# A change to a kernel

A Trainium2 kernel in Tile for eight cores. Each change is traced through the code before it is run; then its result is given, and at the end why.

## The inputs

From the reference program:

~~~python
D_MODEL = 1024
BATCH = 1
SEQ = 256
DEPTH = 2
GLA_HEADS = 4
GLA_VW = D_MODEL // 2
GLA_DV = GLA_VW // GLA_HEADS
GLA_KW = GLA_VW // 2
GLA_DK = GLA_KW // GLA_HEADS
GLA_LORA = 16
GLA_TAU = 16.0
GLA_CHUNK = 64
RWKV_W = D_MODEL - GLA_VW
RWKV_HEAD = 64
RWKV_HEADS = RWKV_W // RWKV_HEAD
RWKV_W_LORA = 32
RWKV_A_LORA = 32
RWKV_G_LORA = 96
RWKV_LNX_EPS = 64e-5
ATT_HEADS = 8
ATT_HEAD = D_MODEL // ATT_HEADS
IDX_HEADS = 8
IDX_DIM = 64
TOPK_MAX = 256
Q_BLOCK = 128
ROPE_THETA = 10000.0
NEG = -1e30
PEER_HEADS = 8
PEER_DKEY = 128
PEER_NKEYS = 128
PEER_N_EXPERTS = PEER_NKEYS * PEER_NKEYS
PEER_TOPK = 16
PEER_TOKEN_BLOCK = 128
DN_ALPHA = (2 * DEPTH) ** 0.25
DN_BETA = (8 * DEPTH) ** -0.25
LN_EPS = 1e-5
N_EVEN = (DEPTH + 1) // 2
N_ODD = DEPTH // 2
GLA_SPLITS = (GLA_KW, GLA_KW, GLA_VW, GLA_VW, GLA_LORA)
RWKV_SPLITS = (RWKV_W, RWKV_W, RWKV_W, RWKV_W_LORA, RWKV_A_LORA, RWKV_G_LORA)
GLA_IN = sum(GLA_SPLITS)
RWKV_IN = sum(RWKV_SPLITS)
F32 = jnp.float32
~~~

The reference program's inputs, by name, type and shape, before any split over the cores:

~~~text
x: bfloat16 [1, 256, 1024]
even_w_in: bfloat16 [1, 1024, 3248]
gla_a_w2: bfloat16 [1, 16, 256]
gla_a_b: bfloat16 [1, 256]
gla_norm_g: bfloat16 [1, 128]
rwkv_mu: bfloat16 [1, 1696]
rwkv_w0: bfloat16 [1, 512]
rwkv_w2: bfloat16 [1, 32, 512]
rwkv_a0: bfloat16 [1, 512]
rwkv_a2: bfloat16 [1, 32, 512]
rwkv_g2: bfloat16 [1, 96, 512]
rwkv_k_k: bfloat16 [1, 512]
rwkv_k_a: bfloat16 [1, 512]
rwkv_r_k: bfloat16 [1, 8, 64]
rwkv_lnx_g: bfloat16 [1, 512]
rwkv_lnx_b: bfloat16 [1, 512]
even_w_out: bfloat16 [1, 1024, 1024]
odd_w_in: bfloat16 [1, 1024, 1864]
odd_w_out: bfloat16 [1, 1024, 1024]
mix_ln_g: bfloat16 [2, 1024]
mix_ln_b: bfloat16 [2, 1024]
peer_w_q: bfloat16 [2, 1024, 1024]
peer_sub_keys: bfloat16 [2, 8, 2, 128, 64]
peer_u: bfloat16 [2, 16384, 1024]
peer_v: bfloat16 [2, 16384, 1024]
ffn_ln_g: bfloat16 [2, 1024]
ffn_ln_b: bfloat16 [2, 1024]
~~~

## The kernel

This version passes the check below. Parts that the changes do not touch are left out, as marked.

~~~python
import numpy as np
import ml_dtypes
from concourse import mybir
import concourse.bass as bass
from concourse.kernels.custom_comms.mesh import (
    tile_mesh_alltoall_device, tile_mesh_allgather_device, tile_mesh_reducescatter_device)
F32 = mybir.dt.float32
BF = mybir.dt.bfloat16
U32 = mybir.dt.uint32
OP = mybir.AluOpType
AF = mybir.ActivationFunctionType
AX = mybir.AxisListType
ALL8 = ("core_a", "core_b", "hbm")
G8 = [list(range(8))]
ALPHA = float(4 ** 0.25)
LN_EPS = 1e-5
LNX_EPS = 64e-5
BIG = 1e30
BLOCKS = ((0, 2, 16), (2, 8, 5), (8, 16, 1))
NC = sum((a1 - a0) * nb for a0, a1, nb in BLOCKS)
def input_shard_spec():
    return {
        "rwkv_w0": (None, ALL8), "rwkv_a0": (None, ALL8), "rwkv_k_k": (None, ALL8),
        "rwkv_k_a": (None, ALL8), "rwkv_lnx_g": (None, ALL8), "rwkv_lnx_b": (None, ALL8),
        "rwkv_r_k": (None, ALL8, None),
        "rwkv_w2": (None, None, ALL8), "rwkv_a2": (None, None, ALL8), "rwkv_g2": (None, None, ALL8),
        "gla_a_w2": (None, None, ("core_a", "core_b")), "gla_a_b": (None, ("core_a", "core_b")),
        "gla_norm_g": (None, "hbm"),
        "peer_u": (None, ALL8, None), "peer_v": (None, ALL8, None),
    }
# ... lines 31 to 80 left out
    code = np.array([16 * a + b for a0, a1, nb in BLOCKS for a in range(a0, a1) for b in range(nb)])
# ... lines 82 to 86 left out
def kernel(tc, ins, outs, dbg=None):
# ... lines 88 to 95 left out
    def D(name, ap):
        if dbg is not None and name in dbg:
            sp.dma_start(out=dbg[name], in_=ap)
    from contextlib import ExitStack
    with ExitStack() as es:
        es.enter_context(nc.allow_low_precision("bf16 operands")) if hasattr(nc, "allow_low_precision") else None
        cp = es.enter_context(tc.sbuf_pool(name="cp", bufs=1))
        psA = es.enter_context(tc.psum_pool(name="psA", bufs=4))
        psB = es.enter_context(tc.psum_pool(name="psB", bufs=4))
        def pA(shape, dt=F32):
            return psA.tile(shape, dt, name="pa", tag="A")
        def pB(shape, dt=F32):
            return psB.tile(shape, dt, name="pb", tag="B")
        cb = cp.tile([128, cb_np.shape[1]], BF, name="cb")
        cf = cp.tile([128, cf_np.shape[1]], F32, name="cf")
        apid = s.partition_id()
        def C(k, p0=0, p1=128):
            o, n = off[k]
            return cb[p0:p1, o:o + n]
        wpool = es.enter_context(tc.sbuf_pool(name="wp", bufs=1))
        xp = es.enter_context(tc.sbuf_pool(name="xp", bufs=1))
        agp = es.enter_context(tc.sbuf_pool(name="ag", bufs=1))
        mp = tc.sbuf_pool(name="mx0", bufs=1)
        m0 = mp.__enter__()
        w0pool = m0
        xT = w0pool.tile([128, 8, 256], BF, name="xT")
        win = w0pool.tile([128, 8, 688], BF, name="win")
        sp.dma_start_transpose(out=xT[:], in_=ins["x"][0])
        W = ins["even_w_in"][0].rearrange("(k p) c -> p k c", p=128)
# ... lines 125 to 138 left out
        tiny = cp.tile([1, 2], F32, name="tiny")
        v.memset(tiny[:], 0.0)
        s.activation(out=tiny[:, 1:2], in_=tiny[:, 0:1], func=AF.Tanh)
        pb = cp.tile([128, 16], BF, name="pb")
        v.memset(pb[:], 0.0)
        lw = cp.tile([128, 2, 64], BF, name="lw")
# ... lines 145 to 158 left out
        pf = cp.tile([128, 16], F32, name="pf")
        om = cp.tile([128, 5], F32, name="om")
        hb = cp.tile([128, 4], F32, name="hb")
# ... lines 162 to 165 left out
        EC = float(np.exp(-0.5) * 0.5)
        scl = cp.tile([128, 2], F32, name="scl")
# ... lines 168 to 171 left out
        ecst = cp.tile([128, 16], F32, name="ecst")
        v.memset(ecst[:], float(np.e))
        epst = cp.tile([128, 3], F32, name="epst")
        v.memset(epst[:], 0.0)
        v.memset(epst[:, 1:2], LN_EPS * 1024 / 4)
        mh = cp.tile([128, 2], F32, name="mh")
        v.memset(mh[:], -0.5)
        onesb = cp.tile([128, 64], BF, name="onesb")
        v.memset(onesb[:], 1.0)
        onesf = cp.tile([128, 128], F32, name="onesf")
# ... lines 182 to 192 left out
        xo = cp.tile([128, 256], BF, name="xo")
        ropet = cp.tile([128, 512], F32, name="ropet")
        ropei = cp.tile([128, 2, 32], F32, name="ropei")
        wo0 = wpool.tile([128, 8, 1024], BF, name="wo0", tag="wo")
        UT = [None, None]
        VV = [None, None]
        wq = [None, None]
        skr = [None, None]
        mark = [g.tensor_copy]
        def load_u(L, qs=range(4), after=None):
            UT[L] = UT[L] or {}
            for q in qs:
                rs = {1: (0, 256), 11: (0,), 12: (256,)}.get(q, (0,))
                q = 1 if q > 3 else q
                for r in rs:
                    n = 256 if q == 1 else 512
                    t = wpool.tile([128, 8, n], BF, name=f"UT{L}{q}{r}", tag=f"UT{q}{r}")
                    if after is not None:
# ... lines 211 to 214 left out
        def load_v(L, qs=range(4), after=None, part=(0, 4)):
            VV[L] = VV[L] or {}
            for q in qs:
                if q not in VV[L]:
                    VV[L][q] = wpool.tile([128, 4, 1024], BF, name=f"VV{L}{q}", tag=f"VV{q}")
                t = VV[L][q]
                e0, e1 = part
                if after is not None:
                    mark[0](out=t[0:1, e0, 0:1], in_=after)
                sp.dma_start(out=t[:, e0:e1], in_=ins["peer_v"][L][q * 512 + 128 * e0:q * 512 + 128 * e1, :].rearrange("(e p) d -> p e d", p=128))
        def load_sk(L, after=None):
            skr[L] = wpool.tile([128, 8, 2, 64], BF, name=f"sk{L}", tag="sk")
            for c in range(2):
                if after is not None:
                    mark[0](out=skr[L][0:1, 0, c, 0:1], in_=after)
                sp.dma_start(out=skr[L][:, :, c, :], in_=ins["peer_sub_keys"][L].rearrange("h c n d -> c n h d")[c])
        def load_wq(L, after=None, k0=0, k1=8):
            wq[L] = wq[L] or wpool.tile([128, 8, 1024], BF, name=f"wq{L}", tag="wq")
            if after is not None:
                mark[0](out=wq[L][0:1, k0, 0:1], in_=after)
            sp.dma_start(out=wq[L][:, k0:k1, :], in_=ins["peer_w_q"][L].rearrange("(k p) c -> p k c", p=128)[:, k0:k1, :])
        def prep_keys(L):
            pk = pB([128, 8, 128], BF)
            for h in range(8):
                pe.transpose(pk[:, h, :], skr[L][:, h].rearrange("n c d -> n (c d)"), ident)
            KT = wpool.tile([128, 8, 128], BF, name=f"KT{L}", tag="KT")
            s.copy(out=KT[:], in_=pk[:])
            KTs.append(KT)
        lnp = cp.tile([128, 4, 512], BF, name="lnp")
        def load_ln(l, after=None):
            for j, nm in enumerate(("mix_ln_g", "mix_ln_b", "ffn_ln_g", "ffn_ln_b")):
                if after is not None:
                    mark[0](out=lnp[0:1, j, l * 256:l * 256 + 1], in_=after)
                sp.dma_start(out=lnp[:, j, l * 256:(l + 1) * 256], in_=ins[nm][l].rearrange("(q c) -> q c", q=4).unsqueeze(1).to_broadcast([4, 32, 256]))
# ... lines 249 to 255 left out
        load_ln(0)
        load_sk(0)
        load_u(0, (0, 1))
        load_wq(0, None, 0, 4)
        caus = wpool.tile([64, 2, 128], F32, name="caus")
        wod = wpool.tile([128, 8, 384], BF, name="wod")
        wki = wpool.tile([128, 8, 136], BF, name="wki")
        WO = ins["odd_w_in"][0].rearrange("(k p) c -> p k c", p=128)
        def load_wod(after, j):
            lo, n = 128 * j, 128
            src = WO[:, :, bass.ds(pid * 128, 128)] if j == 0 else WO[:, :, 896 + 128 * j:1024 + 128 * j]
            if after is not None:
                mark[0](out=wod[0:1, 0, lo:lo + 1], in_=after)
            sp.dma_start(out=wod[:, :, lo:lo + n], in_=src)
        def load_index(after):
            mark[0](out=wqi[0:1, 0, 0:1], in_=after)
            sp.dma_start(out=wqi[:], in_=WO[:, :, 1280:1792])
        def load_ki(after):
            if after is not None:
                mark[0](out=wki[0:1, 0, 64:65], in_=after)
            sp.dma_start(out=wki[:, :, 64:136], in_=WO[:, :, 1792:1864])
        def load_misc(after):
            mark[0](out=ropet[0:1, 0:1], in_=after)
            sp.dma_start(out=ropet[:], in_=rp_d[:, :])
            mark[0](out=ropei[0:1, 0, 0:1], in_=after)
            sp.dma_start(out=ropei[:].rearrange("p a t -> p (a t)"), in_=ri_d[bass.ds(pid * 128, 128), :])
        def load_caus(after):
            mark[0](out=caus[0:1, 0, 0:1], in_=after)
            cs = ca_d.rearrange("(a s l) w (c n) -> s c a l w n", a=2, s=8, c=2)
            for c in range(2):
                sp.dma_start(out=caus[32 * c:32 * c + 32], in_=cs[bass.ds(pid, 1), c].rearrange("s a l w n -> (s a) l w n"))
        ident = C("ident")
        iotI = cp.tile([128, 128, 8], BF, name="iotI")
        iotB = cp.tile([128, 16, 32], BF, name="iotB")
# ... lines 290 to 292 left out
        qbd = cp.tile([128, 2, 8, 2, 16], BF, name="qbd")
        v.memset(qbd[:], 0.0)
        wsb = cp.tile([128, 256], BF, name="wsb")
        v.memset(wsb[:], 0.0)
        def warm(n):
            for i in range(2 * n):
                pw = pB([128, 256])
                pe.matmul(pw[:], lhsT=wsb[:, 0:128], rhs=wsb[:], start=True, stop=True)
        def tick():
            pw = pB([128, 2])
            pe.matmul(pw[:], lhsT=wsb[:, 0:128], rhs=wsb[:, 0:2], start=True, stop=True)
            return pw[0:1, 0:1]
        def T(shape, dt, name):
            return m0.tile(shape, dt, name=name)
        ms = es.enter_context(ExitStack())
        ET = mybir.EngineType
        ms.enter_context(tc.manual_schedule(engines={ET.PE, ET.Activation, ET.DVE, ET.Pool}))
        def proj(c0, m):
            ps = pB([128, 256])
            for k in range(8):
                pe.matmul(ps[0:m, :], lhsT=win[:, k, c0:c0 + m], rhs=xT[:, k, :], start=(k == 0), stop=(k == 7))
            return ps
        def shifted(ps, m, i, nm):
            o = T([128, 256], F32, nm)
            s.activation(out=o[0:m, :], in_=ps[0:m, :], func=AF.Copy, scale=om[0:m, i:i + 1])
            v.scalar_tensor_tensor(out=o[0:m, 1:256], in0=ps[0:m, 0:255], scalar=pf[0:m, i:i + 1], in1=o[0:m, 1:256], op0=OP.mult, op1=OP.add)
            return o
        v3 = lambda ap: ap.rearrange("p (n t) -> p n t", n=2)
        warm(9)
        def proj_to(ps, c0, m):
            for k in range(8):
                pe.matmul(ps[0:m, :], lhsT=win[:, k, c0:c0 + m], rhs=xT[:, k, :], start=(k == 0), stop=(k == 7))
            return ps
        def shift_a(ps, m, i, nm):
            o = T([128, 256], F32, nm)
            s.activation(out=o[0:m, :], in_=ps[0:m, :], func=AF.Copy, scale=om[0:m, i:i + 1])
            return o
        def shift_b(o, ps, m, i):
            v.scalar_tensor_tensor(out=o[0:m, 1:256], in0=ps[0:m, 0:255], scalar=pf[0:m, i:i + 1], in1=o[0:m, 1:256], op0=OP.mult, op1=OP.add)
# ... lines 332 to 336 left out
        KK = shift_a(KKp, 128, 1, "KK")
# ... lines 338 to 346 left out
        LD = T([128, 256], F32, "LD")
# ... lines 348 to 356 left out
        GL = shift_a(GLp, 112, 4, "GL")
        RQp = proj_to(pB([128, 256]), 0, 128)
        rn = T([128, 2], F32, "rn")
        CU = T([128, 2, 129], F32, "CU")
        v.memset(CU[:, :, 0:1], 0.0)
        mid = T([128, 2, 2], F32, "mid")
        EP = T([128, 2, 129], F32, "EP")
        EN = T([128, 2, 129], F32, "EN")
        def decay(p0):
            h = slice(p0, p0 + 64)
            for n in range(2):
                v.tensor_tensor_scan(out=CU[h, n, 1:129], data0=onesf[h], data1=LD[h, n * 128:(n + 1) * 128], initial=0.0, op0=OP.mult, op1=OP.add)
            if p0 == 0:
                v.tensor_scalar(out=rn[:], in0=pss[:], scalar1=1e-24, scalar2=None, op0=OP.max)
                g.tensor_tensor(out=rn[:], in0=rn[:], in1=mh[:], op=OP.pow)
            v.tensor_scalar(out=mid[h, 0, :], in0=CU[h, :, 64], scalar1=scl[h, 1:2], scalar2=None, op0=OP.mult)
            v.tensor_scalar(out=mid[h, 1, :], in0=CU[h, :, 64], scalar1=scl[h, 0:1], scalar2=None, op0=OP.mult)
        def decay_exp(p0, *ns):
            h = slice(p0, p0 + 64)
            for n in ns:
                s.activation(out=EN[h, n, :], in_=CU[h, n, :], func=AF.Exp, scale=scl[h, 1:2], bias=mid[h, 1, n:n + 1])
                s.activation(out=EP[h, n, :], in_=CU[h, n, :], func=AF.Exp, scale=scl[h, 0:1], bias=mid[h, 0, n:n + 1])
# ... lines 379 to 405 left out
        RQ = shift_a(RQp, 128, 0, "RQ")
        kkn = T([64, 256], F32, "kkn")
        v.tensor_tensor(out=v3(kkn[:]), in0=v3(kkr[:]), in1=psr[:], op=OP.mult)
        AR = T([128, 2, 2, 128], BF, "AR")
        BK = T([128, 2, 2, 128], BF, "BK")
        v.scalar_tensor_tensor(out=AR[0:64, :, 0, :], in0=v3(kkn[:]), scalar=-1.0, in1=EP[0:64, :, 0:128], op0=OP.mult, op1=OP.mult)
        v.tensor_tensor(out=BK[0:64, :, 0, :], in0=v3(ka[:]), in1=v3(kkn[:]), op=OP.mult)
        VG = shift_a(VGp, 128, 2, "VG")
# ... lines 414 to 420 left out
        NL = T([128, 2, 2, 128], BF, "NL0")
        v.tensor_tensor(out=NL[:], in0=psL[:], in1=C("nl16").rearrange("p (a t) -> p a t", a=2).unsqueeze(2).to_broadcast([128, 2, 2, 128]), op=OP.mult)
        Lf = T([128, 2, 128], BF, "Lf")
        YX = T([128, 2, 2, 128], BF, "YX0")
        v.tensor_tensor(out=YX[:], in0=NL[:], in1=ident.unsqueeze(1).unsqueeze(1).to_broadcast([128, 2, 2, 128]), op=OP.add)
        esc = T([128, 1], F32, "esc")
        NR = T([128, 2, 3, 128], BF, "NR")
        AG = T([128, 2, 128], BF, "AG")
        m3 = lambda k: C("m2").rearrange("p (a b) -> p a b", a=2)[:, k]
        Vb = T([64, 256], BF, "Vb")
        LM = [T([128, 2, 128], BF, "LM" + k) for k in ("l16", "l32", "l64")]
# ... lines 432 to 437 left out
        def gla_v(n):
            for k in range(8):
                pe.matmul(psv[:, n, :], lhsT=xT[:, k, n * 128:(n + 1) * 128], rhs=win[:, k, 560:688], start=(k == 0), stop=(k == 7))
        def pair():
            return [pA([128, 2, 128]) for _ in range(2)]
        def nl_step(NL):
            ps = pair()
            for n in range(2):
                pe.matmul(ps[n][:, 0, :], lhsT=NL[:, 1, n, :], rhs=NL[:, 0, n, :], start=True, stop=True)
                pe.matmul(ps[n][:, 1, :], lhsT=NL[:, 0, n, :], rhs=NL[:, 1, n, :], start=True, stop=True)
            return ps
        def evac2(ps, it, eng):
            o = T([128, 2, 2, 128], BF, f"NL{it}")
            for n in range(2):
                eng[n](out=o[:, :, n], in_=ps[n][:])
            return o
        def yx_mm(NL, YX):
            ps = pair()
            for n in range(2):
                pe.matmul(ps[n][:, 0, :], lhsT=NL[:, 1, n, :], rhs=YX[:, 0, n, :], start=True, stop=True)
                pe.matmul(ps[n][:, 1, :], lhsT=NL[:, 0, n, :], rhs=YX[:, 1, n, :], start=True, stop=True)
            return ps
        def yx_add(ps, YX, it):
            o = T([128, 2, 2, 128], BF, f"YX{it}")
            for n in range(2):
                v.tensor_tensor(out=o[:, :, n], in0=ps[n][:], in1=YX[:, :, n], op=OP.add)
            return o
        def f_nr(n):
            ps = pB([128, 3, 128])
            pe.matmul(ps[:, 0:2, :], lhsT=BK[0:64, n, 1, :], rhs=AR[0:64, n, :, :], start=True, stop=True)
            pe.matmul(ps[:, 2, :], lhsT=BK[0:64, n, 0, :], rhs=AR[0:64, n, 1, :], start=True, stop=True)
            v.tensor_tensor(out=NR[:, n, 0], in0=ps[:, 0], in1=m3(0), op=OP.mult)
            v.tensor_tensor(out=NR[:, n, 1:3], in0=ps[:, 1:3], in1=m3(1).unsqueeze(1).to_broadcast([128, 2, 128]), op=OP.mult)
        ps = nl_step(NL)
        s.copy(out=Lf[:], in_=psL[:, 1])
# ... lines 473 to 477 left out
        py = yx_mm(NL1, YX)
        NL2 = evac2(ps, 2, (s.copy, s.copy))
        YX = yx_add(py, YX, 1)
# ... lines 481 to 483 left out
        py = yx_mm(NL2, YX)
        NL3 = evac2(ps, 3, (s.copy, s.copy))
        YX = yx_add(py, YX, 2)
        py = yx_mm(NL3, YX)
# ... lines 488 to 493 left out
        YX = yx_add(py, YX, 3)
        decay(64)
        g.tensor_copy(out=pf[:, 9:13], in_=pb[:, 9:13])
        def f_a():
            gla_v(1)
            decay_exp(64, 0)
            f_nr(0)
            s.copy(out=gv[:], in_=psv[:])
# ... lines 502 to 523 left out
        def f_z():
            pz = pB([128, 64])
            pe.matmul(pz[:], lhsT=NR[:, 0, 0, :], rhs=tok[:, 192:256], start=True, stop=True)
            Z = T([128, 64], BF, "Z0")
            v.tensor_copy(out=Z[:], in_=pz[:])
            st["Z0"] = Z
        gtok = T([128, 64], BF, "gtok")
        def gla_a():
            psA2 = pB([128, 2, 128])
            for n in range(2):
                pe.matmul(psA2[:, n, :], lhsT=BK[64:128, n, 1, :], rhs=AR[64:128, n, 1, :], start=True, stop=True)
            st["psA2"] = psA2
            pgt = pB([128, 64], BF)
            pe.transpose(pgt[:], BK[64:128, 0, 1, :], ident[64:128, 64:128])
            s.copy(out=gtok[:], in_=pgt[:])
        def gla_g():
            v.tensor_tensor(out=AG[:], in0=st["psA2"][:], in1=m3(1).unsqueeze(1).to_broadcast([128, 2, 128]), op=OP.mult)
        def f_c():
            gla_a()
            psk = pB([64, 256])
            pe.matmul(psk[:], lhsT=onesb[0:64, :], rhs=st["rk"][:], start=True, stop=True)
            return psk
# ... lines 546 to 548 left out
        for li in range(3):
# ... lines 550 to 552 left out
            TT = T([128, 2, 128], BF, f"TT{li}")
            s.copy(out=TT[:, 0], in_=ps[0][:])
            (v.tensor_copy if li == 2 else s.copy)(out=TT[:, 1], in_=ps[1][:])
            if li == 2:
                f_z()
            ps = pair()
            na = 2 if li < 2 else 1
            YX2 = T([128, 2, 2, 128], BF, f"YY{li}")
            for n in range(2):
# ... lines 562 to 565 left out
            YX = YX2
# ... lines 567 to 575 left out
        SG = T([128, 128], BF, "SG")
# ... lines 577 to 580 left out
        def stats(n, yo):
            bs = T([128, 6], F32, f"bs{n}")
            v.bn_stats(out=bs[:], in_=yo[:])
            v.bn_aggr(out=mvs[n][:], in_=bs[:])
            v.tensor_scalar(out=mvs[n][:, 1:2], in0=mvs[n][:, 1:2], scalar1=LNX_EPS, scalar2=None, op0=OP.add)
            g.tensor_tensor(out=mvs[n][:, 1:2], in0=mvs[n][:, 1:2], in1=mh[:, 0:1], op=OP.pow)
        def norm(n, yo):
            v.tensor_scalar(out=yn[:, n, :], in0=yo[:], scalar1=mvs[n][:, 0:1], scalar2=mvs[n][:, 1:2], op0=OP.subtract, op1=OP.mult)
        psTs = {}
        def turn(n):
            psTs[n] = pB([64, 128], BF)
            pe.transpose(psTs[n][:], yn[:, n, :], ident)
        def finish_a(n):
            v.scalar_tensor_tensor(out=yrs[:, n, :], in0=psTs[n][:], scalar=pf[0:64, 10:11], in1=bv[:, n * 128:(n + 1) * 128], op0=OP.mult, op1=OP.add)
        def finish_b(n):
            v.scalar_tensor_tensor(out=cv[0:64, n], in0=g8(yrs[:, n, :]), scalar=pf[0:64, 11:12], in1=g8(gate[:, n * 128:(n + 1) * 128]), op0=OP.add, op1=OP.mult)
        def gla_b():
            psS = pB([128, 128])
            pe.matmul(psS[64:128, :], lhsT=gtok[:], rhs=gv[:, 0, :], start=True, stop=True)
            s.activation(out=SG[64:128], in_=psS[64:128], func=AF.Copy, scale=esc[64:128])
        def gla_c():
            oG = [pB([128, 128]) for _ in range(2)]
            pe.matmul(oG[0][:], lhsT=AG[:, 0, :], rhs=gv[:, 0, :], start=True, stop=True)
            pe.matmul(oG[1][:], lhsT=AG[:, 1, :], rhs=gv[:, 1, :], start=True, stop=False)
            pe.matmul(oG[1][:], lhsT=AR[64:128, 1, 1, :], rhs=SG[64:128], start=False, stop=True)
            for n in range(2):
                s.activation(out=junk[:, n, :], in_=oG[n][:], func=AF.Square, accum_out=gss[:, n:n + 1])
            return oG
        def gla_d(oG):
            v.tensor_scalar(out=gss[:], in0=gss[:], scalar1=1.0 / 128, scalar2=LN_EPS, op0=OP.mult, op1=OP.add)
            g.tensor_tensor(out=gss[:], in0=gss[:], in1=mh[:], op=OP.pow)
        def gla_e(oG):
            for n in range(2):
                s.activation(out=og[:, n, :], in_=oG[n][:, 64:128], func=AF.Copy, scale=gss[:, n:n + 1])
        def gla_f():
            pso = pB([128, 2, 128], BF)
            for n in range(2):
                pe.transpose(pso[64:128, n, :], og[:, n, :], ident)
            return pso
        def gla_h(pso):
            for n in range(2):
                v.scalar_tensor_tensor(out=cv[64:128, n], in0=g8(pso[64:128, n, :]), scalar=pf[64:128, 12:13], in1=g8(sg[64:128, n * 128:(n + 1) * 128]), op0=OP.mult, op1=OP.mult)
# ... lines 623 to 665 left out
        mark[0] = v.tensor_copy
        load_wq(0, cat[0:1, 7, 1, 15:16], 4, 8)
        load_ki(cat[0:1, 7, 1, 15:16])
        load_wod(cat[0:1, 7, 1, 15:16], 0)
        mark[0] = g.tensor_copy
        prep_keys(0)
        warm(2)
        D("cat", cat[:].rearrange("p a b c -> p (a b c)"))
        rec0 = T([128, 8, 32], BF, "rec0")
        tile_mesh_alltoall_device(tc, rec0[:], cat[:].rearrange("p s a l -> p s (a l)"), replica_groups=G8)
        def outproj(rec, wo):
            ps = pB([128, 256])
            for r in range(8):
                for q in range(4):
                    pe.matmul(ps[32 * q:32 * q + 32, :], lhsT=rec[:, r, :], rhs=wo[:, r, q * 256:(q + 1) * 256],
                              start=(r == 0), stop=(r == 7), tile_position=(0, 32 * q))
            return ps
        def layernorm(ps, xprev, gi, L, nm, nw=0):
            res = xp.tile([128, 256], F32, name="res", tag="res")
            st = xp.tile([128, 3], F32, name="st", tag="st")
            v.scalar_tensor_tensor(out=res[:], in0=xprev, scalar=ALPHA, in1=ps[:], op0=OP.mult, op1=OP.add, accum_out=st[:, 0:1])
            v.tensor_scalar(out=st[:, 2:3], in0=st[:, 0:1], scalar1=-1.0, scalar2=None, op0=OP.mult)
            junk = xp.tile([128, 256], F32, name="junk", tag="junk")
            s.activation(out=junk[:], in_=res[:], func=AF.Square, accum_out=st[:, 1:2])
            pss = pB([128, 3])
            pe.matmul(pss[:], lhsT=cf[:, 0:128], rhs=epst[:], start=True, stop=False)
            pe.matmul(pss[:], lhsT=cf[:, 0:128], rhs=st[:], start=False, stop=True)
            nv = xp.tile([128, 4], F32, name="nv", tag="nv")
            v.tensor_scalar(out=nv[:, 0:1], in0=pss[:, 0:1], scalar1=pss[:, 2:3], scalar2=pss[:, 1:2], op0=OP.mult, op1=OP.add)
            g.tensor_tensor(out=nv[:, 1:2], in0=nv[:, 0:1], in1=mh[:, 0:1], op=OP.pow)
            warm(nw)
            v.scalar_tensor_tensor(out=res[:], in0=res[:], scalar=pss[:, 0:1], in1=lnp[:, gi, L * 256:(L + 1) * 256], op0=OP.subtract, op1=OP.mult)
            xb = xp.tile([128, 256], BF, name="xb" + nm)
            v.scalar_tensor_tensor(out=xb[:], in0=res[:], scalar=nv[:, 1:2], in1=lnp[:, gi + 1, L * 256:(L + 1) * 256], op0=OP.mult, op1=OP.add)
            if nm == "4":
                return None, xb
            xn = xp.tile([128, 256], F32, name="x" + nm)
            v.scalar_tensor_tensor(out=xn[:], in0=res[:], scalar=nv[:, 1:2], in1=lnp[:, gi + 1, L * 256:(L + 1) * 256], op0=OP.mult, op1=OP.add)
            D("x" + nm, xn[:])
            return xn, xb
        def own_xT(xb):
            pst = pB([128, 2, 128], BF)
            for h in range(2):
                pe.transpose(pst[:, h, :], xb[:, h * 128:(h + 1) * 128], ident)
            mine = agp.tile([128, 4, 2, 32], BF, name="xmine", tag="xmine")
            v.tensor_copy(out=mine[:], in_=pst[:].rearrange("p h (q t) -> p q h t", q=4))
            return mine
        def gather(mine):
            ev = agp.tile([128, 8, 8, 32], BF, name="xev", tag="xev")
            tile_mesh_allgather_device(tc, ev[:].rearrange("p r k l -> p r (k l)"), mine[:].rearrange("p q h t -> p (q h t)"),
                                       "R P F -> S P R F", replica_groups=G8)
            return ev
        def nat(ev, k):
            return ev[:, :, k, :].rearrange("p r (a l) -> p a r l", a=2)
        ps = outproj(rec0, wo0)
        wo1 = wpool.tile([128, 8, 1024], BF, name="wo1", tag="wo")
        def load_wo1(a, b, after):
            for i in range(a, b):
                mark[0](out=wo1[0:1, 2 * i, 0:1], in_=after)
                sp.dma_start(out=wo1[:, 2 * i:2 * i + 2, :], in_=ins["odd_w_out"][0].rearrange("(r p) c -> p r c", p=128)[:, 2 * i:2 * i + 2, :])
# ... lines 726 to 729 left out
        wqi = late.tile([128, 8, 512], BF, name="wqi")
        def peer(L, xn, xb, nm):
            with tc.sbuf_pool(name=f"pf{L}", bufs=1, reuse_waits="tile") as fp, tc.manual_schedule(engines={ET.PE, ET.Activation, ET.DVE, ET.Pool, ET.SP}):
                F = lambda shape, dt, name: fp.tile(shape, dt, name=name)
                mine = own_xT(xb)
                warm(1)
                ev = gather(mine)
                first = ev[0:1, 0, 0, 0:1]
                if L == 0:
                    mark[0] = s.copy
                    load_v(L, (0,), after=mine[0:1, 0, 0, 0:1])
                    mark[0] = g.tensor_copy
                    load_u(L, (2, 3), after=first)
                    load_v(L, (1, 2), after=first)
                else:
                    mark[0] = s.copy
                    load_v(L, (0,), after=mine[0:1, 0, 0, 0:1], part=(2, 4))
                    mark[0] = g.tensor_copy
                    load_u(L, (12, 2, 3), after=first)
                    load_v(L, (1,), after=first)
                    load_v(L, (2,), after=first, part=(0, 2))
                s.activation(out=tiny[:, 1:2], in_=mine[0:1, 0, 0, 0:1], func=AF.Gelu)
                KT = KTs[L]
                pq = pB([128, 8, 32])
                for h in range(8):
                    for k in range(8):
                        pe.matmul(pq[:, h, :], lhsT=wq[L][:, k, 128 * h:128 * h + 128], rhs=mine[:, k // 2, k % 2, :], start=(k == 0), stop=(k == 7))
                warm(1)
                qe = qbd[:].rearrange("p t (j h) e l -> p t h e j l", h=2)
# ... lines 759 to 770 left out
                PH = {}
                def uphase(i0, i1):
                    for i in range(i0, i1):
                        b, u = divmod(i, 2)
                        if u == 0:
                            PH[b] = pA([128, 2, 256])
                        for k in range(8):
                            pe.matmul(PH[b][:, u, :], lhsT=UT[L][i][:, k, :], rhs=nat(ev, k), start=(k == 0), stop=(k == 7))
                def gelu(b):
                    s.activation(out=hs[:, 2 * b:2 * b + 2, :], in_=PH[b][:], func=AF.Gelu)
                S = F([128, 2, 2, 128], F32, "S")
                Wk = F([128, 2, 2, 128], F32, "Wk")
                V16 = F([128, 2, 2, 16], F32, "V16")
                TC = [(t, c) for t in range(2) for c in range(2)]
# ... lines 785 to 811 left out
                BV = F([128, 2, 16], F32, "BV")
# ... lines 813 to 824 left out
                AB = F([128, 2, 2, 16], U32, "AB")
# ... lines 826 to 834 left out
                PD = F([128, 2, 3, 16], BF, "PD")
                v.tensor_tensor(out=PD[:, :, 0:2].rearrange("p t c a -> p t (c a)"), in0=oh[:, :, 0], in1=oh[:, :, 1], op=OP.add)
                PX = F([128, 2, 3, 8, 16], BF, "PX")
                hm = C("h16").rearrange("p (h k) -> p h k", h=8)
                pks = [[F([128, 2, 16], BF, f"pki{t}"), F([128, 16], BF, f"pkg{t}")] for t in range(2)]
                def spread(t, w0, w1):
                    n = w1 - w0
                    v.tensor_tensor(out=PX[:, t, w0:w1], in0=PD[:, t, w0:w1].unsqueeze(2).to_broadcast([128, n, 8, 16]),
                                    in1=hm.unsqueeze(1).to_broadcast([128, n, 8, 16]), op=OP.mult)
                    pp = pB([128, n, 16])
                    for w in range(w0, w1):
                        pe.matmul(pp[:, w - w0, :], lhsT=PX[:, t, w].rearrange("p h k -> p (h k)"), rhs=C("s16"), start=True, stop=True)
                    return pp
                gelu(2)
                uphase(8, 9)
                pp = [spread(t, 0, 2) for t in range(2)]
                def gates(t):
                    v.tensor_reduce(out=sm[:, t:t + 1], in_=ex[t][:], axis=AX.X, op=OP.add)
                    v.reciprocal(out=sm[:, t:t + 1], in_=sm[:, t:t + 1])
                    v.tensor_scalar(out=PD[:, t, 2], in0=ex[t][:], scalar1=sm[:, t:t + 1], scalar2=None, op0=OP.mult)
                gates(0)
                for t in range(2):
                    v.tensor_copy(out=pks[t][0][:], in_=pp[t][:])
                grecs, gss = [], [F([128, 128, 16], BF, f"gs{t}") for t in range(2)]
                bc8 = lambda ap, h: ap[:, 8 * h:8 * h + 8].unsqueeze(1).to_broadcast([128, 128, 8])
                OH = {}
                def hot(t, h, w):
                    OH[t, h, w] = fp.tile([128, 128, 8], BF, name=f"oh{t}{h}{w}", tag=f"oh{w}{(2 * t + h) % 3}")
                    v.tensor_tensor(out=OH[t, h, w][:], in0=iotI[:], in1=bc8(pks[t][0][:, w], h), op=OP.is_equal)
                def weigh(t, h):
                    v.tensor_tensor(out=OH[t, h, 0][:], in0=OH[t, h, 0][:], in1=bc8(pks[t][1][:], h), op=OP.mult)
                def outer(t, h):
                    for hf in range(2):
                        pg = pB([128, 4, 128])
                        for u in range(4):
                            pe.matmul(pg[:, u, :], lhsT=OH[t, h, 1][:, :, 4 * hf + u], rhs=OH[t, h, 0][:, :, 4 * hf + u], start=True, stop=True)
                        l0 = 8 * h + 4 * hf
                        s.copy(out=gss[t][:, :, l0:l0 + 4].rearrange("p i l -> p l i"), in_=pg[:])
                def send(t):
                    grec = F([128, 8, 16, 16], BF, f"grec{t}")
                    tile_mesh_alltoall_device(tc, grec[:].rearrange("p r i l -> p r (i l)"), gss[t][:].rearrange("p (S i) l -> p S (i l)", S=8), replica_groups=G8)
                    grecs.append(grec)
                gelu(3)
                uphase(9, 10)
                pp = spread(0, 2, 3)
                uphase(10, 11)
                hot(0, 0, 1)
                hot(0, 0, 0)
                hot(0, 1, 1)
                v.tensor_copy(out=pks[0][1][:], in_=pp[:, 0])
                weigh(0, 0)
                hot(0, 1, 0)
                gates(1)
                weigh(0, 1)
                gelu(4)
                uphase(11, 12)
                outer(0, 0)
                uphase(12, 13)
                outer(0, 1)
                send(0)
                gelu(5)
                mark[0] = s.copy
                if L == 1:
                    load_v(L, (2,), after=gss[0][0:1, 0, 15:16], part=(2, 4))
                load_v(L, (3,), after=gss[0][0:1, 0, 15:16])
                mark[0] = g.tensor_copy
                pp = spread(1, 2, 3)
                hot(1, 0, 1)
                hot(1, 0, 0)
                v.tensor_copy(out=pks[1][1][:], in_=pp[:, 0])
                weigh(1, 0)
                hot(1, 1, 1)
                hot(1, 1, 0)
                weigh(1, 1)
                uphase(13, 15)
                gelu(6)
                outer(1, 0)
                uphase(15, 16)
                gelu(7)
                outer(1, 1)
                send(1)
                Ys = [pA([128, 512]) for _ in range(3)]
                def hsg(tt, i2):
                    lh = hs[:, i2, tt * 128:(tt + 1) * 128]
                    h3 = lh.rearrange("p (r l) -> p r l", r=8)
                    v.tensor_tensor(out=h3, in0=h3, in1=grecs[tt][:, :, i2, :], op=OP.mult)
                def vmul(Y, tt, c0, i2):
                    n = Y.shape[-1]
                    pe.matmul(Y[:], lhsT=hs[:, i2, tt * 128:(tt + 1) * 128], rhs=VV[L][i2 // 4][:, i2 % 4, c0:c0 + n], start=(i2 == 0), stop=(i2 == 15))
                def vphase(tt, i0, i1):
                    for i2 in range(i0, i1):
                        hsg(tt, i2)
                        for h in range(2 - tt):
                            vmul(Ys[2 * tt + h], tt, 512 * h, i2)
                vphase(0, 0, 6)
                if L == 0:
                    mark[0] = s.copy
                    load_index(tick())
                    mark[0] = g.tensor_copy
                    load_u(1, (0,), after=grecs[1][0:1, 0, 0, 0:1])
                vphase(0, 6, 16)
                vphase(1, 0, 4)
                if L == 0:
                    done = tick()
                vphase(1, 4, 16)
                yb = F([128, 3, 512], BF, "yb")
                v.tensor_copy(out=yb[:, 0], in_=Ys[0][:])
                s.copy(out=yb[:, 1], in_=Ys[1][:])
                if L == 0:
                    mark[0] = s.copy
                    load_misc(done)
                    load_ln(1, done)
                    load_caus(done)
                    mark[0] = g.tensor_copy
                    s.copy(out=wki[:, :, 0:64], in_=wki[:, :, 64:128])
                v.tensor_copy(out=yb[:, 2], in_=Ys[2][:])
                yr = F([128, 3, 512], BF, "yr")
                Yl = [pA([128, 256]) for _ in range(2)]
                yc = F([128, 2, 256], BF, "yc")
                for h in range(2):
                    for i2 in range(16):
                        vmul(Yl[h], 1, 512 + 256 * h, i2)
                        if L == 0 and 16 * h + i2 == 7:
                            mark[0] = s.copy
                            load_wo1(0, 1, tick())
                            mark[0] = g.tensor_copy
                    v.tensor_copy(out=yc[:, h, 0:128], in_=Yl[h][:, 0:128])
                    s.copy(out=yc[:, h, 128:256], in_=Yl[h][:, 128:256])
                if L == 0:
                    mark[0] = s.copy
                    load_sk(1, yc[0:1, 1, 128:129])
                    load_wq(1, yc[0:1, 1, 128:129], 0, 4)
                    mark[0] = g.tensor_copy
                yl = [F([128, 256], BF, f"yl{h}") for h in range(2)]
                ex3 = [(yr[:].rearrange("p a b -> p (a b)"), yb[:].rearrange("p a b -> p (a b)"))] + [(yl[h][:], yc[:, h]) for h in range(2)]
                with tc.collective(replica_groups=G8, shared_outs=[o for o, _ in ex3], sems=3) as cc:
                    inc = [cc.remote_dma_broadcast_einops(o, i, remote_sem=m, rearrange="R (S p) n -> S (R p) n") for (o, i), m in zip(ex3, cc.sems)]
                    for (o, _), m, n in zip(ex3, cc.sems, inc):
                        cc.wait_inc(m, n, acquire=[o])
                sel = C("sel").rearrange("p (t m) -> p t m", t=2)
                ps = pB([128, 256])
                for tt in range(2):
                    for q in range(4):
                        j = q + 4 * tt
                        src = yl[j - 6][:] if j > 5 else yr[:, j // 2, 256 * (j % 2):256 * (j % 2) + 256]
                        pe.matmul(ps[32 * q:32 * q + 32, :], lhsT=sel[:, tt, :], rhs=src,
                                  start=(tt == 0), stop=(tt == 1), tile_position=(0, 32 * q))
                return layernorm(ps, xn[:], 2, L, nm, 3 if L == 0 else 0)
        x2, x2b = peer(0, x1, x1b, "2")
        with tc.sbuf_pool(name="mx1", bufs=1, reuse_waits="tile") as m1, tc.manual_schedule(engines={ET.PE, ET.Activation, ET.DVE, ET.Pool, ET.SP}):
            F = lambda shape, dt, name: m1.tile(shape, dt, name=name)
            rope = ropet[:].rearrange("p (a t) -> p a t", a=2)
            mine = own_xT(x2b)
            xk = lambda k: mine[:, k // 2, k % 2, :]
            psk = pB([128, 32])
            for k in range(8):
                pe.matmul(psk[:], lhsT=wki[:, k, 0:128], rhs=xk(k), start=(k == 0), stop=(k == 7))
            kib = F([128, 32], BF, "kib")
            v.tensor_copy(out=kib[:], in_=psk[:])
            psq = pB([128, 4, 32])
            qib = F([128, 4, 32], BF, "qib")
            def qproj(c):
                for k in range(8):
                    pe.matmul(psq[:, c, :], lhsT=wqi[:, k, 128 * c:128 * c + 128], rhs=xk(k), start=(k == 0), stop=(k == 7))
            qproj(0)
            pks = pB([128, 32])
            pe.matmul(pks[:], lhsT=C("swi"), rhs=kib[:], start=True, stop=True)
            k1 = F([128, 32], F32, "k1")
            v.tensor_tensor(out=k1[:], in0=kib[:], in1=ropei[:, 0, :], op=OP.mult)
            k2 = F([128, 32], F32, "k2")
            v.tensor_tensor(out=k2[:], in0=pks[:], in1=ropei[:, 1, :], op=OP.mult)
            kir = F([128, 32], BF, "kir")
            v.tensor_tensor(out=kir[:], in0=k1[:], in1=k2[:], op=OP.add)
            kall = F([128, 8, 32], BF, "kall")
            mark[0] = s.copy
            load_wod(kir[0:1, 0:1], 1)
            mark[0] = g.tensor_copy
            ev = agp.tile([128, 8, 8, 32], BF, name="xev", tag="xev")
            ex2 = [(kall[:], kir[:]), (ev[:].rearrange("p r k l -> p r (k l)"), mine[:].rearrange("p q h t -> p (q h t)"))]
            with tc.collective(replica_groups=G8, shared_outs=[o for o, _ in ex2], sems=2) as cc:
                inc = [cc.remote_dma_broadcast_einops(o, i, remote_sem=m, repeat="R P F -> S P R F") for (o, i), m in zip(ex2, cc.sems)]
                for (o, _), m, n in zip(ex2, cc.sems, inc):
                    cc.wait_inc(m, n, acquire=[o])
            for c in range(1, 4):
                qproj(c)
            v.tensor_copy(out=qib[:], in_=psq[:])
            pqs = pB([128, 4, 32])
            pe.matmul(pqs[:], lhsT=C("swi"), rhs=qib[:], start=True, stop=True)
            psw = pB([128, 2])
            for k in range(8):
                for hh in range(4):
                    pe.matmul(psw[32 * hh:32 * hh + 32, :], lhsT=xk(k), rhs=wki[:, k, 128 + hh:136:4], start=(k == 0), stop=(k == 7), tile_position=(0, 32 * hh))
            bc4 = lambda ap: ap.unsqueeze(1).to_broadcast([128, 4, 32])
            q1 = F([128, 4, 32], F32, "q1")
            v.tensor_tensor(out=q1[:], in0=qib[:], in1=bc4(ropei[:, 0, :]), op=OP.mult)
            q2 = F([128, 4, 32], F32, "q2")
            v.tensor_tensor(out=q2[:], in0=pqs[:], in1=bc4(ropei[:, 1, :]), op=OP.mult)
            qir = F([128, 4, 32], BF, "qir")
            v.tensor_tensor(out=qir[:], in0=q1[:], in1=q2[:], op=OP.add)
            wib = F([128, 2], BF, "wib")
            v.tensor_copy(out=wib[:], in_=psw[:])
            wif = F([128, 2], F32, "wif")
            v.tensor_copy(out=wif[:], in_=wib[:])
            wsel = F([128, 2, 32], BF, "wsel")
            for c in range(2):
                v.tensor_scalar(out=wsel[:, c, :], in0=C("s32"), scalar1=wif[:, c:c + 1], scalar2=None, op0=OP.mult)
            psqk = pA([128, 2, 256])
            def aproj(j):
                for k in range(8):
                    pe.matmul(psqk[:, j, :], lhsT=wod[:, k, 128 * j:128 * j + 128], rhs=nat(ev, k), start=(k == 0), stop=(k == 7))
            knat = kall[:].rearrange("p r (a l) -> p a r l", a=2)
            pss = [pA([128, 256]) for _ in range(2)]
            rl = [F([128, 256], BF, f"rl{c}") for c in range(2)]
            for c in range(2):
                for hh in range(4):
                    o = 64 * (hh % 2)
                    pe.matmul(pss[c][32 * hh:32 * hh + 32, :], lhsT=qir[o:o + 64, 2 * c + hh // 2, :], rhs=knat[o:o + 64], start=True, stop=True, tile_position=(o, 32 * hh))
            s.activation(out=rl[0][:], in_=pss[0][:], func=AF.Relu)
            v.tensor_scalar(out=rl[1][:], in0=pss[1][:], scalar1=0.0, scalar2=None, op0=OP.max)
            pst = pB([64, 128])
            for cc in range(2):
                for c in range(2):
                    pe.matmul(pst[32 * cc:32 * cc + 32, :], lhsT=wsel[:, c, :], rhs=rl[c][:, 128 * cc:128 * cc + 128], start=(c == 0), stop=(c == 1), tile_position=(0, 32 * cc))
            scr = F([64, 128], F32, "scr")
            v.scalar_tensor_tensor(out=scr[:], in0=pst[:], scalar=float(8 ** -0.5 * 64 ** -0.5), in1=caus[:, 1, :], op0=OP.mult, op1=OP.add)
            mark[0] = s.copy
            load_wod(rl[0][0:1, 0:1], 2)
            mark[0] = g.tensor_copy
            load_u(1, (11,), after=kall[0:1, 0, 0:1])
            mark[0] = s.copy
            load_wo1(1, 2, rl[0][0:1, 0:1])
            mark[0] = g.tensor_copy
            warm(2)
            aproj(0)
            aproj(1)
            qkb = F([128, 2, 256], BF, "qkb")
            s.copy(out=qkb[:], in_=psqk[:])
            psqs = pA([128, 2, 256])
            pe.matmul(psqs[:], lhsT=C("swa"), rhs=qkb[:], start=True, stop=True)
            qks = F([128, 2, 256], BF, "qks")
            s.copy(out=qks[:], in_=psqs[:])
            bc2 = lambda ap: ap.unsqueeze(1).to_broadcast([128, 2, 256])
            a1 = F([128, 2, 256], F32, "a1")
            g.tensor_tensor(out=a1[:], in0=qkb[:], in1=bc2(rope[:, 0, :]), op=OP.mult)
            a2 = F([128, 2, 256], F32, "a2")
            g.tensor_tensor(out=a2[:], in0=qks[:], in1=bc2(rope[:, 1, :]), op=OP.mult)
            qk = F([128, 2, 256], BF, "qk")
            psv = pB([128, 256])
            for k in range(8):
                pe.matmul(psv[:], lhsT=wod[:, k, 256:384], rhs=nat(ev, k), start=(k == 0), stop=(k == 7))
            vT = F([128, 256], BF, "vT")
            s.copy(out=vT[:], in_=psv[:])
            pvt = pB([128, 2, 128], BF)
            for t in range(2):
                pe.transpose(pvt[:, t, :], vT[:, t * 128:(t + 1) * 128], ident)
            vt = F([128, 2, 128], BF, "vt")
            s.copy(out=vt[:], in_=pvt[:])
            mark[0] = s.copy
            load_wo1(2, 4, vt[0:1, 0, 0:1])
            mark[0] = g.tensor_copy
            V = F([64, 64], F32, "V")
            wk = F([64, 128], F32, "wk")
            src = scr
            for it in range(8):
                v.max(out=V[:, 8 * it:8 * it + 8], in_=src[:])
                if it < 7:
                    v.match_replace(out=wk[:], in_to_replace=V[:, 8 * it:8 * it + 8], in_values=src[:], imm_value=-3e38)
                    src = wk
            Vo = F([64, 64], F32, "Vo")
            v.tensor_copy(out=Vo[0:32], in_=V[32:64])
            v.tensor_copy(out=Vo[32:64], in_=V[0:32])
            v.tensor_tensor(out=V[:], in0=V[:], in1=Vo[:, ::-1], op=OP.max)
            thr = F([64, 1], F32, "thr")
            v.tensor_reduce(out=thr[:], in_=V[:], axis=AX.X, op=OP.min)
            mb = F([64, 128], BF, "mb")
            v.scalar_tensor_tensor(out=mb[:], in0=scr[:], scalar=thr[:], in1=caus[:, 0, :], op0=OP.is_lt, op1=OP.max)
            v.tensor_tensor(out=qk[:], in0=a1[:], in1=a2[:], op=OP.add)
            psl = [pB([128, 128]), pB([128, 256])]
            for t in (1, 0):
                pe.matmul(psl[t][:], lhsT=qk[:, 0, t * 128:(t + 1) * 128], rhs=qk[:, 1, 0:128 * (t + 1)], start=True, stop=False)
            ma = F([128, 2, 2, 128], BF, "ma")
            tile_mesh_allgather_device(tc, ma[:].rearrange("p c t n -> p (c t) n"), mb[:], "R (w p) n -> S (R p) w n", sizes={"w": 4, "p": 16}, replica_groups=G8)
            SC = float(128 ** -0.5)
            pr = [None] * 2
            nmx = F([128, 2], F32, "nmx")
# ... lines 1120 to 1130 left out
            for t in (1, 0):
# ... lines 1132 to 1137 left out
                pTs[t] = F([128, t + 1, 128], BF, f"pTs{t}")
                (s.copy if t == 1 else v.tensor_copy)(out=pTs[t][:], in_=pT[:])
            oT = F([128, 8, 2, 16], BF, "oT")
            for t in (1, 0):
                po = pA([128, 128])
                for u in range(t + 1):
                    pe.matmul(po[:], lhsT=vt[:, u, :], rhs=pTs[t][:, u, :], start=(u == 0), stop=(u == t))
                (s.copy if t == 1 else v.tensor_copy)(out=oT[:, :, t, :], in_=po[:].rearrange("p (r l) -> p r l", r=8))
            prep_keys(1)
            warm(1)
            rec1 = F([128, 8, 32], BF, "rec1")
            tile_mesh_alltoall_device(tc, rec1[:], oT[:].rearrange("p r t l -> p r (t l)"), replica_groups=G8)
            mark[0] = v.tensor_copy
            load_wq(1, oT[0:1, 0, 0, 0:1], 4, 8)
            load_v(1, (0,), after=oT[0:1, 0, 0, 0:1], part=(0, 2))
            mark[0] = g.tensor_copy
# ... lines 1154 to 1156 left out
        fx = [agp.tile([128, 2, 256], BF, name=f"fx{q}") for q in range(4)]
        with tc.collective(replica_groups=G8, shared_outs=[f[:] for f in fx], sems=4) as cc:
            inc = [cc.remote_dma_broadcast_einops(fx[q][:], x4b[32 * q:32 * q + 32], remote_sem=cc.sems[q], repeat="R (w l) n -> S (R l) w n", sizes={"w": 2, "l": 16}) for q in range(4)]
            for q in range(4):
                cc.wait_inc(cc.sems[q], inc[q], acquire=[fx[q][:]])
        ov = outs[0][0].rearrange("(a p) (q c) -> q p a c", a=2, q=4)
        for q in range(4):
            (sp, s)[q % 2].dma_start(out=ov[q], in_=fx[q][:])
~~~

## The check

Each version is built for the chip and then run in the instruction-level simulator with its race detector on. The run must end, and the outputs must be finite and agree with the reference within bounds. A version can fail by a data race, a semaphore race, a deadlock, NaN or inf, wrong values, a read of memory that it has not written, or a refusal by the build. The simulator fills memory that was never written with NaN and refuses most reads of bytes that still belong to an earlier tile. Tile gives a tile its slot at its first write; tiles of one tag take their slots in the order in which the code first writes them, while other ready work may be reordered; a deadlock over slots is found when the kernel is built.

## Change 1, to the kernel above

~~~diff
--- before.py
+++ after.py
@@ -1006,15 +1006,8 @@
             kir = F([128, 32], BF, "kir")
             v.tensor_tensor(out=kir[:], in0=k1[:], in1=k2[:], op=OP.add)
             kall = F([128, 8, 32], BF, "kall")
-            mark[0] = s.copy
-            load_wod(kir[0:1, 0:1], 1)
-            mark[0] = g.tensor_copy
-            ev = agp.tile([128, 8, 8, 32], BF, name="xev", tag="xev")
-            ex2 = [(kall[:], kir[:]), (ev[:].rearrange("p r k l -> p r (k l)"), mine[:].rearrange("p q h t -> p (q h t)"))]
-            with tc.collective(replica_groups=G8, shared_outs=[o for o, _ in ex2], sems=2) as cc:
-                inc = [cc.remote_dma_broadcast_einops(o, i, remote_sem=m, repeat="R P F -> S P R F") for (o, i), m in zip(ex2, cc.sems)]
-                for (o, _), m, n in zip(ex2, cc.sems, inc):
-                    cc.wait_inc(m, n, acquire=[o])
+            tile_mesh_allgather_device(tc, kall[:], kir[:], "R P F -> S P R F", replica_groups=G8)
+            ev = gather(mine)
             for c in range(1, 4):
                 qproj(c)
             v.tensor_copy(out=qib[:], in_=psq[:])
~~~

### Trace

1. The diff has one hunk in the `mx1` block, in three parts.
(a) `mark[0] = s.copy`, `load_wod(kir[0:1, 0:1], 1)` and `mark[0] = g.tensor_copy` go: one Activation copy and one SP DMA, touching `wod` columns 128:256.
(b) The `tc.collective` with `sems=2` goes. It carried `kall` and `ev` in one exchange, with two `wait_inc` calls.
(c) `tile_mesh_allgather_device` for `kall` and `ev = gather(mine)` come in: tags `xev` and `xmine`, shapes [128,8,32] and [128,8,256].

2. Part (c), shapes. `kir` is [128,32] and `kall` is [128,8,32], with spec "R P F -> S P R F". With R = 8, P = 128 and F = 32 each receiver holds 128 x 8 x 32, which is `kall`. `gather` sends `mine` as [128, 4*2*32 = 256] into `ev` as [128, 8, 256]. Both views equal the ones in the removed `ex2` list. Both operands are BF in SBUF, which DMA reaches.

3. Part (c), names. Is `ev` still defined for `nat(ev, k)` in `aproj` and the V projection? `gather` ends in `return ev`, and the tile there has shape [128, 8, 8, 32] and tag `xev`, as in the removed line. `gather` was defined before `peer` and uses only `agp` and `tc`. The name closes.

4. Part (c), slots and reuse. `agp` has `bufs=1`, so the new `xev` takes the slot of the one from `peer(0)`. Its readers were `uphase(0..16)`; the last, `uphase(15, 16)`, precedes `gelu(7)`, `send(1)` and the exchange of `yr`. The slot's order against local readers comes from the tile release. Could a remote core still be reading its old `ev` when data arrives? Each core's arrival in the `peer(0)` output exchange and in the new `kall` gather follows its own `uphase`, and `gather(mine)` is the same helper call that `peer` makes. `mine` was written by `own_xT(x2b)` before the hunk. `kall` is a fresh tile in `m1`, and its source `kir` is written by the DVE add just above.

5. Part (b), waits that go. `wait_inc(..., acquire=[o])` for `kall` guarded `knat`, and for `ev` guarded `nat(ev, k)`. Each helper receives its own output tile, so each output has its own exchange. With separate exchanges no count is shared between the two payloads. The exchanges come one after the other instead of together, which bears on time. No cycle appears: all eight cores issue `kall` and then `ev` in the same order, and neither source depends on the other's output.

6. Part (a), the marker state. `mark[0]` is set back to `g.tensor_copy` after `load_sk`/`load_wq` in `peer(0)`. The next use here sets `s.copy` again before `load_wod(rl[0][0:1, 0:1], 2)`. Dropping the switch alone has no effect on later markers.

7. Part (a), the load itself. Who else writes `wod[:, :, 128:256]`? In `load_wod`, `lo, n = 128 * j, 128`, and both the marker and the DMA touch only `lo:lo + n`.
 - j = 0: `load_wod(cat[0:1, 7, 1, 15:16], 0)` writes 0:128.
 - j = 1: the removed call wrote 128:256, from `WO[:, :, 1024:1152]`.
 - j = 2: `load_wod(rl[0][0:1, 0:1], 2)` writes 256:384.
No other printed line writes `wod`, and neither collective helper receives it.

8. Is the range read? `aproj(1)` runs `pe.matmul(psqk[:, 1, :], lhsT=wod[:, k, 128:256], rhs=nat(ev, k), ...)`. At k = 0 it reads columns 128:256 of row block 0; at k = 4 and k = 7 the same columns of blocks 4 and 7. All eight reads touch unwritten bytes. `wod` is one `wpool` tile with its own name and `bufs=1`, so its slot is held from the j = 0 write, and no earlier iteration left weights there.

9. Does anything hide it? `psqk[:, 1, :]` goes through `s.copy` to `qkb[:, 1]`, then through rotation to `qk[:, 1]`, the key side of `psl[t]` for t = 1 and t = 0. Those are the attention logits, so never-written content would travel through the softmax to `oT` and the output. Nothing overwrites `qkb[:, 1]` or masks it by selection. The tile framework orders accesses that exist; it has no write to order here.

10. Weighing: the replaced exchanges hold on shapes, names, slots and order. The missing j = 1 load is met on every schedule and on every core. The first bad access is the k = 0 matmul of `aproj(1)`, reading SBUF that nothing wrote. The forecast is failure by a read of never-written memory.

Verdict before the run: it reads memory that it has not written, or goes out of bounds (chance of passing: 3 in 100).

### Result

The version read memory that it had not written, or went out of bounds.

~~~text
concourse.bass_interp.WorkerFailure: Worker process crashed during simulation: 1 (exit code 1), 2 (exit code 1), 3 (exit code 1), 4 (exit code 1), 5 (exit code 1), 6 (exit code 1), 7 (exit code 1), 8 (exit code 1)
Worker 1 raised RuntimeError: Attempt to read data for sbuf tensor wod_219 (id: 33) accessed memory that's uninitialized
(The other workers' errors are in this exception's `raised`, and on stderr.)
~~~

## Trying a fix

Steps 7 and 8 found this fault. The message's `wod_219` is the `wod` tile, whose columns 128:256 only the removed `load_wod(kir[0:1, 0:1], 1)` wrote and `aproj(1)` reads. Workers 1 to 8 all stop there. The repair must supply that load before `aproj(1)`; its old place, with its `mark[0]` switch, suits, since `kir` is ready.

~~~diff
--- before.py
+++ after.py
@@ -1007,4 +1007,7 @@
             v.tensor_tensor(out=kir[:], in0=k1[:], in1=k2[:], op=OP.add)
             kall = F([128, 8, 32], BF, "kall")
+            mark[0] = s.copy
+            load_wod(kir[0:1, 0:1], 1)
+            mark[0] = g.tensor_copy
             tile_mesh_allgather_device(tc, kall[:], kir[:], "R P F -> S P R F", replica_groups=G8)
             ev = gather(mine)
~~~

The restored call writes all of `wod` columns 128:256 for the eight row blocks before `aproj(1)` reads them, and Tile orders that read after the DMA. The two separate gathers stay. The remaining risk is a second fault that the first hid: a semaphore race between the two back-to-back exchanges, or a remote write into `xev` or `kall` that no longer has an order against a peer's earlier use. Both use the helper already used elsewhere, so a pass is likelier. Chance of passing: 82 in 100.

The patched version passed the check.

The run confirms that the restored load closes the fault and that the two separate gathers pass the check, race detector included; the patched version was not run on a chip. "Workers 1 to 8 all stop there" goes too far: all eight crashed, but only Worker 1's error is printed. The patch cures the fault and gives up only the load's removal. By the code, the load could also stand beside `load_wod(rl[0][0:1, 0:1], 2)`, before `aproj(1)`; that placement was not run.

## Why change 1 failed

The rule that decides, that bytes must be written before they are read, comes from the check. Before the change, the load marked by `kir` supplied the slice, and Tile ordered the read in `aproj(1)` after it.

A chip would be harmed too (not run): by the code, no instruction loads the columns of `WO` that feed `qk[:, 1]`, so the logits would come from whatever bytes SBUF held there.

The trace in hindsight. Steps 7 and 8 decided it and hold against the printed code. Step 9's placing of `qk[:, 1]` on the key side (the `rhs`) for t = 1 and t = 0 is right, though its path through the softmax rests on left-out lines. Two slips do not touch the verdict. Step 1 lists the tag `xmine` among what comes in, but that tile is `mine`, made by `own_xT(x2b)` before the hunk. Step 4 names only `uphase` as reader of the old `xev`, but the markers given `after=first` in `load_u` and `load_v` read it too. The first run stopped at the read and left open step 4's question of remote readers and slot reuse and step 5's on separate exchanges. The patched version keeps both gathers and passed, so the check found no race or deadlock in them. That the unwritten bytes are columns 128:256 rests on the code, and the pass once that slice alone was loaded again bears it out.

To carry over. When an edit removes or replaces lines, list every load or other write that goes with them, and for each slice that is still read find the remaining writer before the first read; a sliced weight tile can lose one slice while its name and its other slices look intact.
